# A change to a kernel

A Trainium2 kernel in raw Bass. Each change is traced through the code before it is run; then its result is given, and at the end why.

## The inputs

From the reference program:

~~~python
D_MODEL = 1024
BATCH = 1
SEQ = 1024
DEPTH = 2
GRID_W = 64
CTX_LEN = 256
N_MIXERS = 3
Q_BLOCK = 128
ROPE_THETA = 10000.0
NORM_EPS = 1e-6
GQA_HEAD_DIM = 128
GQA_HEADS = D_MODEL // GQA_HEAD_DIM
GQA_KV_HEADS = GQA_HEADS // 4
GQA_GROUP = GQA_HEADS // GQA_KV_HEADS
GQA_WIDTH = GQA_HEADS * GQA_HEAD_DIM
GQA_KV_WIDTH = GQA_KV_HEADS * GQA_HEAD_DIM
GQA_PROJ = 2 * GQA_WIDTH + 2 * GQA_KV_WIDTH
NA_HEAD_DIM = 64
NA_HEADS = D_MODEL // NA_HEAD_DIM
NA_WIDTH = NA_HEADS * NA_HEAD_DIM
NA_KH = 8
NA_KW = 16
NA_PROJ = 4 * NA_WIDTH
MLA_HEADS = 8
MLA_Q_LORA = 512
MLA_KV_LORA = 256
MLA_NOPE = 128
MLA_ROPE = 64
MLA_V = 128
MLA_WIDTH = MLA_HEADS * MLA_V
MLA_PROJ = MLA_Q_LORA + MLA_KV_LORA + MLA_ROPE + MLA_WIDTH
kernel_name = 'hybrid_gqa_natten_mla_prefix_dit'
_drawn_inputs = setup_inputs
def setup_inputs(seed: int = 0) -> dict:
    key = jax.random.key(seed)
    ks = jax.random.split(key, 24)
    f32 = jnp.float32
    D = D_MODEL
    n_a = len(range(0, DEPTH, N_MIXERS))
    n_b = len(range(1, DEPTH, N_MIXERS))
    n_c = len(range(2, DEPTH, N_MIXERS))
    def dense(k, shape):
        return jax.random.normal(k, shape, f32) * shape[-2] ** -0.5
    def gain(k, shape):
        return 1.0 + 0.05 * jax.random.normal(k, shape, f32)
    return {
        'x': jax.random.normal(ks[0], (BATCH, SEQ, D), f32),
        'c': jax.random.normal(ks[1], (BATCH, D), f32),
        'ctx': jax.random.normal(ks[2], (BATCH, CTX_LEN, D), f32),
        'c_ctx': jax.random.normal(ks[3], (D,), f32),
        'mod_w': 0.5 * dense(ks[4], (DEPTH, D, 3 * D)),
        'mod_b': 0.01 * jax.random.normal(ks[5], (DEPTH, 3 * D), f32),
        'norm_g': gain(ks[6], (DEPTH, D)),
        'final_g': gain(ks[7], (D,)),
        'ga_w_in': dense(ks[8], (n_a, D, GQA_PROJ)),
        'ga_q_g': gain(ks[9], (n_a, GQA_HEAD_DIM)),
        'ga_k_g': gain(ks[10], (n_a, GQA_HEAD_DIM)),
        'ga_w_out': dense(ks[11], (n_a, GQA_WIDTH, D)),
        'na_w_in': dense(ks[12], (n_b, D, NA_PROJ)),
        'na_rpb': 0.1 * jax.random.normal(ks[13], (n_b, NA_HEADS, 2 * NA_KH - 1, 2 * NA_KW - 1), f32),
        'na_w_out': dense(ks[14], (n_b, NA_WIDTH, D)),
        'mla_w_in': dense(ks[15], (n_c, D, MLA_PROJ)),
        'mla_q_g': gain(ks[16], (n_c, MLA_Q_LORA)),
        'mla_kv_g': gain(ks[17], (n_c, MLA_KV_LORA)),
        'mla_w_uq': dense(ks[18], (n_c, MLA_Q_LORA, MLA_HEADS * (MLA_NOPE + MLA_ROPE))),
        'mla_w_ukv': dense(ks[19], (n_c, MLA_KV_LORA, MLA_HEADS * (MLA_NOPE + MLA_V))),
        'mla_w_out': dense(ks[20], (n_c, MLA_WIDTH, D)),
    }
def setup_inputs(seed=0):
    import zlib
    import numpy as np
    out = dict(_drawn_inputs(seed))
    spreads = {}
    factors = {'ctx': 3.382, 'mod_b': 8.0, 'norm_g': 8.0, 'ga_q_g': 8.0, 'ga_k_g': 8.0, 'na_rpb': 8.0}
    for name, (base, spread) in spreads.items():
        noise = np.random.default_rng([zlib.crc32(name.encode()), seed]).standard_normal(out[name].shape)
        drawn = base * np.exp(spread * noise) if base else spread * noise
        out[name] = __import__('jax').numpy.asarray(drawn.astype(out[name].dtype))
    for name, factor in factors.items():
        out[name] = (out[name] * factor).astype(out[name].dtype)
    return out
~~~

## The kernel

This version passes the check below. Parts that the changes do not touch are left out, as marked.

~~~python
from contextlib import ExitStack, contextmanager
import numpy as np
import concourse.bass as bass
from concourse import mybir
ALU = mybir.AluOpType
ACT = mybir.ActivationFunctionType
F32 = mybir.dt.float32
F32R = mybir.dt.float32r
AX = mybir.AxisListType.X
P = 128
D = 1024
KT = D // P
NCTX, NLAT = 256, 1024
T = NCTX + NLAT
TT = T // P
CT = NCTX // P
GRID_W = 64
EPS = 1e-6
THETA = 10000.0
HD = 128
QH, KVH = 8, 2
# ... lines 22 to 30 left out
ALL_CHUNKS = [(0, NCTX), (NCTX, 512), (NCTX + 512, 512)]
LAT_CHUNKS = [(NCTX, 512), (NCTX + 512, 512)]
def rope_tables():
    nf = HD // 4
    inv = (np.float32(THETA) ** (-np.arange(nf, dtype=np.float32) / np.float32(nf))).astype(np.float32)
# ... lines 36 to 39 left out
    cos, sin = np.ones((HD, T), np.float32), np.zeros((HD, T), np.float32)
    sign = np.where((np.arange(HD) // nf) % 2 == 0, -1.0, 1.0).astype(np.float32)[:, None]
    cos[:, NCTX:], sin[:, NCTX:] = np.cos(ang), np.sin(ang) * sign
# ... lines 43 to 59 left out
class Core:
# ... lines 61 to 65 left out
    def sb(self, name, shape, dt=F32):
        size = int(np.prod(shape[1:])) * 4
        size = (size + 63) // 64 * 64
        for r in self.free:
            if r[0] + size <= r[1]:
                at = r[0]
                r[0] += size
                return self.nc.alloc_sbuf_tensor_at(name, shape, dt, offset=at)
        raise ValueError(f"{name}: {size} bytes in {self.free}")
    def ps(self, name, shape):
        return self.stack.enter_context(self.nc.psum_tensor(name, shape, F32))
    def sem(self, name):
        self.sems.append(self.nc.alloc_semaphore(name=name))
        return self.sems[-1]
# ... lines 80 to 88 left out
        for sem in old:
# ... lines 90 to 105 left out
class NormSteps:
    PARTS = [(0, NCTX, 1), (NCTX, NLAT, 0)]
    def __init__(self, c, consts, l, xt, hi, lo, mod, sums):
        self.consts, self.l, self.xt, self.hi, self.lo, self.mod, self.sums = consts, l, xt, hi, lo, mod, sums
        self.t_ = c.sb(f"scaled{l}", [P, 2, T])
        self.root, self.inv = c.sb(f"root{l}", [P, TT]), c.sb(f"inv{l}", [P, TT])
        self.rb = c.ps(f"rb{l}", [P, 3, 512])
        self.summed, self.rooted, self.recd, self.spread = (
            c.sem(f"{x}{l}") for x in ("summed", "rooted", "recip_done", "inv_spread"))
        self.scaled, self.his, self.los = (c.sem(f"{x}{l}") for x in ("scaled", "h_hi", "h_lo"))
    def roots(self, act):
        act.wait_ge(self.summed, 1)
        act.activation(self.root[:, :], self.sums, ACT.Sqrt, bias=self.consts["eps"][:, :],
                       scale=1.0 / D).then_inc(self.rooted, 1)
    def reciprocals(self, dve):
        dve.wait_ge(self.rooted, 1)
        dve.reciprocal(self.inv[:, :], self.root[:, :]).then_inc(self.recd, 1)
    def spread_inverses(self, pe):
        pe.wait_ge(self.recd, 1)
        for t in range(TT):
            at = t * P + (512 - NCTX if t >= CT else 0)
            last = pe.transpose(self.rb[:, at // 512, at % 512:at % 512 + P],
                                self.inv[:, t:t + 1].broadcast_to([P, P]), self.consts["ident"][:, :])
        last.then_inc(self.spread, 1)
    def high_parts(self, act):
        for k in range(KT):
            for j, (a, n, s) in enumerate(self.PARTS):
                act.wait_ge(self.scaled, 2 * k + j + 1)
                act.activation(self.hi[:, k, a:a + n], self.t_[:, k % 2, a:a + n], ACT.Identity,
                               bias=self.mod[:, self.l, k, s:s + 1]).then_inc(self.his, 1)
    def scale_and_low(self, dve, midway=lambda: None):
        rb = self.rb[:, :, :].rearrange("p a n -> p (a n)")
        def low(k):
            for j, (a, n, s) in enumerate(self.PARTS):
# ... lines 140 to 144 left out
        for k in range(KT):
            for j, (a, n, s) in enumerate(self.PARTS):
                if k >= 2:
                    dve.wait_ge(self.los, 2 * (k - 2) + j + 1)
                dve.scalar_tensor_tensor(out=self.t_[:, k % 2, a:a + n], in0=self.xt[:, k, a:a + n],
                                         scalar=self.mod[:, self.l, 8 + k, s:s + 1],
                                         in1=rb[:, 512 * j:512 * j + n],
# ... lines 152 to 157 left out
class FirstWeights:
# ... lines 159 to 161 left out
    def load(self, sp):
        sp.dma_start(self.wbuf[0][:, :, :], self.w[:, self.col0:self.col0 + 256]
                     .rearrange("(k p) n -> p k n", p=P)).then_inc(self.loaded, 16)
# ... lines 165 to 171 left out
PIECES = 3 * KT
class ModSteps:
    def __init__(self, c, io, consts, l, mod, cols, cs, slots, turn):
        self.io, self.consts, self.l, self.mod, self.cols, self.cs, self.turn = io, consts, l, mod, cols, cs, turn
# ... lines 176 to 178 left out
        self.mps = c.ps(f"mps{l}", [P, 2, 512])
        self.loaded = [c.sem(f"wmod_loaded{l}_{i}") for i in range(slots)]
        self.mm, self.rows, self.colst, self.colsd, self.gains = (c.sem(f"{x}{l}") for x in (
            "mod_mm", "mod_rows_done", "mod_turned", "mod_cols_done", "mod_gains"))
    def load(self, sp, pieces=range(PIECES)):
        for n in pieces:
            j, k = n // KT, n % KT
            if n >= self.slots:
                sp.wait_ge(self.mm, n - self.slots + 1)
            sp.dma_start(self.w[n % self.slots][:, :], self.io["mod_w"][self.l, k * P:(k + 1) * P, j * D:(j + 1) * D]
                         ).then_inc(self.loaded[n % self.slots], 16)
    def product(self, pe, n):
        j, k = n // KT, n % KT
        if j and k == 0:
            pe.wait_ge(self.rows, j)
        pe.wait_ge(self.loaded[n % self.slots], 16 * (n // self.slots + 1))
        for b in range(2):
            last = pe.matmul(self.mps[0:2, b, :], self.cs[:, k:16:KT],
                             self.w[n % self.slots][:, b * 512:(b + 1) * 512],
                             start=(k == 0), stop=(k == KT - 1))
        last.then_inc(self.mm, 1)
        if k == KT - 1:
            pe.wait_ge(self.rows, j + 1)
            if j:
                pe.wait_ge(self.colsd, j)
            for m in range(KT):
                last = pe.transpose(self.turn[:, 2 * m:2 * m + 2], self.mrow[:, m * P:(m + 1) * P],
                                    self.consts["ident"][0:2, 0:2])
            last.then_inc(self.colst, 1)
    def vectors(self, dve, j):
        l, mod, cols = self.l, self.mod, self.cols
        dve.wait_ge(self.mm, (j + 1) * KT)
        dve.tensor_copy(self.mrow[:, :].rearrange("p (j n) -> p j n", j=2), self.mps[0:2, :, :]).then_inc(self.rows, 1)
        dve.wait_ge(self.colst, j + 1)
        at = 24 * l + KT * j
        dve.tensor_tensor(mod[:, l, KT * j:KT * (j + 1), :], self.turn.rearrange("p (j s) -> p j s", s=2),
                          cols[:, at:at + KT].unsqueeze(2).broadcast_to([P, KT, 2]), ALU.add).then_inc(self.colsd, 1)
        dve.wait_ge(self.colsd, j + 1)
        if j == 1:
            for s in range(2):
                dve.scalar_tensor_tensor(out=mod[:, l, 8:16, s], in0=mod[:, l, 8:16, s], scalar=1.0,
                                         in1=cols[:, 48 + 8 * l:56 + 8 * l], op0=ALU.add,
                                         op1=ALU.mult).then_inc(self.gains, 1)
def prologue(c, io, consts, xt, hi, lo, mod, cols, first):
    nc = c.nc
    ident, ones, cs = consts["ident"], consts["ones"], consts["silu_cols"]
    with c.scope(AREA_MID):
        small = c.ps("small", [P, 512])
        sums, sq = c.sb("x_sums", [P, TT]), c.sb("x_squares", [P, D])
# ... lines 228 to 230 left out
        norm = NormSteps(c, consts, 0, xt, hi, lo, mod, sums[:, :])
        with c.place((AREA_MID[1] - 20, AREA_MID[1]), AREA_STAGE):
            vectors = ModSteps(c, io, consts, 0, mod, cols, cs, 7, small[:, 256:256 + 2 * KT])
        with c.place(AREA_H):
            xin = c.sb("xin", [P, TT, D])
        tps = c.ps("tps", [P, 2, 512])
        cst, cst0 = c.sem("const_ready"), c.sem("const_zeroed")
        s_vec, s_x = c.sem("vec_loaded"), [c.sem(f"x_loaded{t}") for t in range(TT)]
        silu, csd, stored, vt = c.sem("silu_done"), c.sem("cs_done"), c.sem("xt_stored"), c.sem("vec_turned")
        turned = c.sem("turned")
        taken = [c.sem("first_half_taken"), c.sem("second_half_taken")]
        with c.block() as block:
            @block.gpsimd
            def _(pool):
                pool.memset(ones[:, :], 1.0).then_inc(cst, 1)
                pool.memset(ident[:, :], 0.0).then_inc(cst0, 1)
                pool.memset(consts["eps"][:, :], EPS).then_inc(cst, 1)
                pool.wait_ge(cst0, 1)
                pool.affine_select(out=ident[:, :], in_=ident[:, :], compare_op=ALU.not_equal, fill=1.0,
# ... lines 250 to 253 left out
            def _(sp):
# ... lines 255 to 260 left out
                for t in range(TT):
                    src = io["ctx"][0, t * P:(t + 1) * P] if t < CT else io["x"][0, (t - CT) * P:(t - CT + 1) * P]
                    sp.dma_start(xin[:, t, :], src).then_inc(s_x[t], 16)
                vectors.load(sp)
                first.load(sp)
                for half in taken:
                    sp.wait_ge(half, TT)
# ... lines 268 to 270 left out
            def _(pe):
                pe.wait_ge(cst, 3)
                pe.wait_ge(silu, 1)
                pe.transpose(small[:, 64:80], vec[0:16, :], ident[0:16, 0:16])
                pe.transpose(small[:, 80:146], vec2[0:66, :], ident[0:66, 0:66]).then_inc(vt, 1)
                for t in range(TT):
                    pe.wait_ge(s_x[t], 16)
                    for b in range(2):
                        if t:
                            pe.wait_ge(taken[b], t)
                        for k in range(4):
                            last = pe.transpose(tps[:, b, k * P:(k + 1) * P],
                                                xin[:, t, (4 * b + k) * P:(4 * b + k + 1) * P], ident[:, :])
                        last.then_inc(turned, 1)
                pe.wait_ge(csd, 2)
                norm.spread_inverses(pe)
                for n in range(PIECES):
                    vectors.product(pe, n)
            @block.scalar
            def _(act):
                act.wait_ge(s_vec, 16 * 6)
                act.activation(vec[0:16, :], vec[0:16, :], ACT.Silu).then_inc(silu, 1)
                for t in range(TT):
                    act.wait_ge(turned, 2 * t + 1)
                    act.copy(xt[:, 0:4, t * P:(t + 1) * P],
# ... lines 296 to 298 left out
                    act.activation(sq[:, :], xin[:, t, :], ACT.Square, accum_out=sums[:, t:t + 1]).then_inc(squared, 1)
                act.wait_ge(squared, TT)
                act.sem_inc(norm.summed, 1)
                norm.roots(act)
                norm.high_parts(act)
            @block.vector
            def _(dve):
# ... lines 306 to 308 left out
                for t in range(TT):
                    dve.wait_ge(turned, 2 * t + 2)
                    dve.tensor_copy(xt[:, 4:8, t * P:(t + 1) * P],
                                    tps[:, 1, :].rearrange("p (k q) -> p k q", k=4)).then_inc(taken[1], 1)
                norm.reciprocals(dve)
                vectors.vectors(dve, 0)
                vectors.vectors(dve, 1)
                dve.wait_ge(vectors.gains, 2)
                norm.scale_and_low(dve, lambda: vectors.vectors(dve, 2))
def normalise(c, io, consts, l, xt, hi, lo, mod, first):
    with c.scope(AREA_MID):
        sums = c.ps(f"sums{l}", [P, 512])
        norm = NormSteps(c, consts, l, xt, hi, lo, mod, sums[:, 0:TT])
        sq, acc = c.sb(f"sq{l}", [P, 2, T]), c.sb(f"sq_sum{l}", [P, T])
        stored, sqd, added = c.sem(f"x_stored{l}"), c.sem(f"x_squared{l}"), c.sem(f"squares_added{l}")
        with c.block() as block:
# ... lines 325 to 328 left out
            def _(sp):
                first.load(sp)
# ... lines 331 to 333 left out
            def _(pe):
                pe.wait_ge(added, KT)
                for t in range(TT):
                    last = pe.matmul(norm.sums[:, t:t + 1], acc[:, t * P:(t + 1) * P], consts["ones"][:, :],
                                     start=True, stop=True)
                last.then_inc(norm.summed, 1)
                norm.spread_inverses(pe)
            @block.scalar
            def _(act):
                for k in range(KT):
                    if k >= 2:
                        act.wait_ge(added, k - 1)
                    act.activation(sq[:, k % 2, :], xt[:, k, :], ACT.Square).then_inc(sqd, 1)
                norm.roots(act)
                norm.high_parts(act)
            @block.vector
            def _(dve):
                for k in range(KT):
                    dve.wait_ge(sqd, k + 1)
                    if k:
                        dve.wait_ge(added, k)
                        dve.tensor_tensor(acc[:, :], acc[:, :], sq[:, k % 2, :], ALU.add).then_inc(added, 1)
                    else:
                        dve.tensor_copy(acc[:, :], sq[:, 0, :]).then_inc(added, 1)
                norm.reciprocals(dve)
                norm.scale_and_low(dve)
def project(c, tag, w, col0, pairs, hi, lo, wbuf, chunks, func=None, scale=1.0, dest=None, dram=None,
# ... lines 361 to 365 left out
    with c.scope(AREA_STAGE):
        ps = c.ps(f"pp{tag}", [P, 2, 3, 512])
# ... lines 368 to 372 left out
        lanes = [(j, a, n, sum(m for _, m in chunks[:j])) for j, (a, n) in enumerate(chunks)]
        with c.block() as block:
# ... lines 375 to 406 left out
            def _(act):
                if not residual:
                    act.sem_inc(out_done, 2)
                def high(i, s):
                    act.wait_ge(loaded, 16 * i + 16)
                    act.copy(whi[:, :, s * P:(s + 1) * P], raw[:, :, s * P:(s + 1) * P]).then_inc(w_hi, 1)
                def out(i, s):
# ... lines 414 to 419 left out
                    for j, a, n, o in lanes:
# ... lines 421 to 424 left out
                        last = act.activation(to, ps[:, s, j, 0:n], func, scale=scale)
# ... lines 426 to 436 left out
            def _(dve):
# ... lines 438 to 445 left out
                def add(i, s):
# ... lines 447 to 449 left out
                    for j, a, n, o in lanes:
                        dve_gate = gate[:, bass.ds(16 + 2 * i + s, 1), 1 if a < NCTX else 0]
                        last = dve.scalar_tensor_tensor(
                            out=dst[:, m, a:a + n].rearrange("p a n -> p (a n)"), in0=ps[:, s, j, 0:n],
# ... lines 454 to 471 left out
            def _(pe):
                with pe.Fori(0, pairs) as i:
                    for s in range(2):
                        pe.wait_ge(w_lo, 2 * i + s + 1)
                        pe.wait_ge(out_done, 2 * i + s + 1)
                        for j, a, n, o in lanes:
                            for k in range(KT):
                                ws = slice(s * P, (s + 1) * P)
                                acc = ps[:, s, j, 0:n]
# ... lines 481 to 485 left out
def project_values(c, tag, w, col0, blocks, hi, lo, bufs, ahead, dest=None, split=None):
# ... lines 487 to 489 left out
    with c.scope():
        ps = c.ps(f"pv{tag}", [P, 2, 512])
# ... lines 492 to 500 left out
        with c.block() as block:
            @block.sync
            def _(sp):
                def body(i, b, last):
                    src, at = ahead if last else (w, col0 + 256 * i + 256)
                    sp.wait_ge(w_lo, i + 1)
                    sp.dma_start(bufs[(b + 1) % B][0][:, :, :], src[:, bass.ds(at, 256)]
# ... lines 508 to 510 left out
            def _(act):
                def body(i, b, last):
                    raw, whi, _ = bufs[(b + 1) % B]
                    if B > 1:
                        act.wait_ge(loaded, 16 * i + 16)
                        act.wait_ge(out_lo, TT * i + 2)
                        act.copy(whi[:, :, :], raw[:, :, :]).then_inc(w_hi, 1)
                    if split:
                        for t in range(TT):
                            act.wait_ge(mm, TT * i + t + 1)
                            act.copy(split[0][:, t, :], ps[:, t % 2, 0:256]).then_inc(out_hi, 1)
                    if B == 1:
                        act.wait_ge(loaded, 16 * i + 16)
                        act.wait_ge(mm, TT * i + TT)
                        act.copy(whi[:, :, :], raw[:, :, :]).then_inc(w_hi, 1)
                rounds(act, body)
            @block.vector
            def _(dve):
                dve.sem_inc(w_lo, 1)
                dve.sem_inc(out_lo, 2)
                def body(i, b, last):
                    raw, whi, wlo = bufs[(b + 1) % B]
                    def low():
                        dve.wait_ge(w_hi, i + 1)
                        dve.tensor_tensor(wlo[:, :, :], raw[:, :, :], whi[:, :, :], ALU.subtract).then_inc(w_lo, 1)
                    for t in range(TT):
                        if B > 1 and t == TT // 2:
                            low()
                        if split:
                            dve.wait_ge(out_hi, TT * i + t + 1)
                            dve.tensor_tensor(split[1][:, t, :], ps[:, t % 2, 0:256], split[0][:, t, :],
                                              ALU.subtract).then_inc(out_lo, 1)
                        else:
                            dve.wait_ge(mm, TT * i + t + 1)
                            dve.tensor_copy(dest[:, t, bass.ds(i * 256, 256)], ps[:, t % 2, 0:256]).then_inc(out_lo, 1)
                    if B == 1:
                        low()
                rounds(dve, body)
            @block.tensor
            def _(pe):
                def body(i, b, last):
                    _, whi, wlo = bufs[b]
                    pe.wait_ge(w_lo, i + 1)
                    for t in range(TT):
                        pe.wait_ge(out_lo, TT * i + t + 1)
                        acc = ps[:, t % 2, 0:256]
                        for k in range(KT):
                            tok = slice(t * P, (t + 1) * P)
                            pe.matmul(acc, hi[:, k, tok], whi[:, k, :], start=(k == 0), stop=False)
                            pe.matmul(acc, hi[:, k, tok], wlo[:, k, :], start=False, stop=False)
                            last_mm = pe.matmul(acc, lo[:, k, tok], whi[:, k, :], start=False, stop=(k == KT - 1))
                        last_mm.then_inc(mm, 1)
                rounds(pe, body)
def norm_and_rotate(c, io, consts, mod, cols, qk, khi, klo):
    nc = c.nc
    N = QH + KVH
# ... lines 567 to 583 stand in the diff
            if m in POOL_SIN:
                eng.wait_ge(sinp, POOL_SIN.index(m) + 1)
            else:
                eng.wait_ge(sind, m + 1 - sum(x < m for x in POOL_SIN))
        with c.block() as block:
            @block.sync
            def _(sp):
                sp.dma_start(cos[:, :], io["cos"]).then_inc(tabs, 16)
                sp.dma_start(sin[:, :], io["sin"]).then_inc(tabs, 16)
                vectors.load(sp, range(6))
                for m in range(N):
                    sp.wait_ge(normed, 2 * (m + 1))
                    if m >= 3:
                        sp.wait_ge(done, m - 2)
                    for b in range(4):
# ... lines 599 to 654 stand in the diff
                        dve.tensor_tensor(rot[:, m % 3, :], rot[:, m % 3, :], sin[:, :], ALU.mult).then_inc(sind, 1)
                    dve.wait_ge(cosd, m + 1)
                    wait_sin(dve, m)
                    dve.tensor_tensor(qk[:, m, :], cq[:, m % 3, :], rot[:, m % 3, :], ALU.add).then_inc(done, 1)
# ... lines 659 to 666 stand in the diff
                    bank = rb[:, :, :].rearrange("p a n -> p (a n)")
                    for a, n, at in ((0, NCTX, 0), (NCTX, NLAT, 512)):
# ... lines 669 to 691 stand in the diff
                    if m >= 3:
                        pool.wait_ge(done, m - 2)
                    pool.tensor_tensor(cq[:, m % 3, :], qk[:, m, :], cos[:, :], ALU.mult).then_inc(cosd, 1)
                    if m - 1 in POOL_SIN:
                        times_sin(m - 1)
GQA_TILES = [(NCTX + P * j, T) for j in range(NLAT // P)] + [(P * j, NCTX) for j in range(CT)]
GQA_N = len(GQA_TILES)
GQA_GROUPS = GQA_N // 2
S_RING = 5
def key_chunks(p):
    n = GQA_TILES[p % GQA_N][1]
    return [(a, min(512, n - a)) for a in range(0, n, 512)]
CHUNKS_BEFORE = [sum(len(key_chunks(q)) for q in range(p)) for p in range(GQA_N + 1)]
CHUNKS = CHUNKS_BEFORE[-1]
def chunk_no(p, k):
    return CHUNKS_BEFORE[p % GQA_N] + k + (p // GQA_N) * CHUNKS
def score_bank(p, k):
    return (3 * (p % GQA_N) + k) % S_RING
def bank_user_before(p, k):
    q, j = p, k
    while True:
        j -= 1
        if j < 0:
            q -= 1
            j = len(key_chunks(q)) - 1
        if score_bank(q, j) == score_bank(p, k):
            return chunk_no(q, j)
def at_least(eng, sem, per, h, no):
    if isinstance(h, int) and per * h + no + 1 <= 0:
        return
    eng.wait_ge(sem, h * per + (no + 1))
def grouped_attention(c, io, consts, qk, khi, klo, vhi, vlo):
    nc = c.nc
    with c.scope(AREA_H, (AREA_QKV[1], AREA_W[1])):
        qhi, qlo = c.sb("qhi", [P, T], F32R), c.sb("qlo", [P, T], F32R)
        prob = c.sb("prob", [P, 5, T])
        pthi = c.sb("pthi", [P, 2, TT, 256], F32R)
        ptlo = c.sb("ptlo", [P, 2, TT, 256], F32R)
        cthi = c.sb("cthi", [P, CT, 256], F32R)
        ctlo = c.sb("ctlo", [P, CT, 256], F32R)
        g = c.sb("gate_in", [P, T])
        inv = c.sb("inv_sums", [P, 256])
        mx, sums = c.sb("mx", [P, 5, 3]), c.sb("sums", [P, GQA_N, 3])
        nm, tot, rec = c.sb("nm", [P, 5]), c.sb("tot", [P, GQA_N]), c.sb("rec", [P, GQA_N])
        S, TB, O = c.ps("S", [P, S_RING, 512]), c.ps("TB", [P, 2, 512]), c.ps("O", [P, 512])
        q_hi, q_lo = c.sem("gq_hi"), c.sem("gq_lo")
        qkd, mxd, nmd, expd = c.sem("g_scores"), c.sem("g_max"), c.sem("g_negmax"), c.sem("g_exp")
        totd, recd, gated, invd = c.sem("g_total"), c.sem("g_recip"), c.sem("g_gated"), c.sem("g_inv")
# ... lines 740 to 755 left out
        Q0, Q1, QC = (NCTX, 512), (NCTX + 512, 512), (0, NCTX)
# ... lines 757 to 764 left out
        with c.block() as block:
            @block.sync
            def _(sp):
                def load(h):
                    at_least(sp, gated, GQA_GROUPS, h, -1)
                    sp.dma_start(g[:, :], io["gd"][bass.ds(h, 1), :, :].rearrange("a p n -> p (a n)")).then_inc(gl, 16)
                load(0)
                for head in range(NH):
                    src = bass.AP(tensor=io["bias"].tensor, offset=head * BIAS_ROWS * BIAS_W,
# ... lines 774 to 777 left out
                with sp.Fori(1, QH) as h:
                    load(h)
                sp.wait_ge(skewed, 16 * NH)
            @block.tensor
            def _(pe):
# ... lines 783 to 793 left out
                def turn(h, p, k):
# ... lines 795 to 798 left out
                    for b in range(n // P):
                        last = pe.transpose(TB[:, no % 2, b * P:(b + 1) * P],
                                            prob[:, p % 5, a + b * P:a + (b + 1) * P], consts["ident"][:, :])
                    last.then_inc(td, 1)
                def product(h, kv, gr, second, k):
                    q = (2 * gr + 1) % GQA_N
                    if q < 8:
                        blocks = [[range(0), range(0, 2), range(2, 5)], [range(5, 7), range(7, 9), range(9, 10)]][second][k]
                    else:
                        blocks = [[range(0), range(0), range(0, 1)], [range(0), range(0), range(1, 2)]][second][k]
                    if 0 in blocks:
                        at_least(pe, lod, CHUNKS, h, chunk_no(2 * gr + 1, len(key_chunks(q)) - 1))
                        at_least(pe, recd, GQA_GROUPS, h, gr)
                        at_least(pe, od, GQA_GROUPS, h, gr - 1)
                        for s in range(2):
                            pe.transpose(O[:, 256 + s * P:256 + (s + 1) * P],
                                         rec[:, q - 1 + s:q + s].broadcast_to([P, P]), consts["ident"][:, :])
                    n = GQA_TILES[q][1] // P
                    hi, lo = (cthi, ctlo) if q >= 8 else (pthi[:, (q // 2) % 2, :, :], ptlo[:, (q // 2) % 2, :, :])
                    for t in blocks:
                        vs = slice(kv * HD, (kv + 1) * HD)
                        pe.matmul(O[:, 0:256], vhi[:, t, vs], hi[:, t, :], start=(t == 0), stop=False)
                        pe.matmul(O[:, 0:256], vhi[:, t, vs], lo[:, t, :], start=False, stop=False)
                        last = pe.matmul(O[:, 0:256], vlo[:, t, vs], hi[:, t, :], start=False, stop=(t == n - 1))
                        if t == n - 1:
                            last.then_inc(pvd, 1)
                def body(h, kv, kvp, tail=False):
                    prev = kvp is not None
                    for p in range(TAIL - 1 if tail else GQA_N):
# ... lines 828 to 830 left out
                        for k in range(3):
                            if k < len(turns):
                                turn(h, q, k)
                            if k < len(chunks):
                                scores(h, kv, p, k)
                            if live(gr, prev, tail):
                                product(h, kvp if gr < 0 else kv, gr, p % 2, k)
                runs(pe, body, lambda h, kv: body(h, kv, kv, tail=True))
            @block.vector
            def _(dve):
# ... lines 841 to 849 left out
                def reciprocal(h, gr):
                    q = (2 * gr) % GQA_N
                    n = len(key_chunks(q))
                    at_least(dve, expd, CHUNKS, h, chunk_no(2 * gr + 1, n - 1))
                    dve.tensor_reduce(tot[:, q:q + 2], sums[:, q:q + 2, 0:n], AX, ALU.add).then_inc(totd, 1)
                    at_least(dve, totd, GQA_GROUPS, h, gr)
                    dve.reciprocal(rec[:, q:q + 2], tot[:, q:q + 2]).then_inc(recd, 1)
# ... lines 857 to 864 left out
                def out(h, gr):
# ... lines 866 to 868 left out
                    dve.tensor_copy(inv[:, :], O[:, 256:512]).then_inc(invd, 1)
                    at_least(dve, invd, GQA_GROUPS, h, gr)
                    dve.tensor_tensor(qk[:, bass.ds(head, 1), tok:tok + 256].rearrange("p a n -> p (a n)"),
                                      O[:, 0:256], inv[:, :], ALU.mult).then_inc(od, 1)
                def body(h, kv, kvp, tail=False):
                    prev = kvp is not None
                    for p in range(TAIL if tail else GQA_N):
# ... lines 876 to 887 left out
                        if p % 2 == 1 and live((p - 3) // 2, prev, tail):
                            reciprocal(h, (p - 3) // 2)
                runs(dve, body, lambda h, kv: body(h, kv, kv, tail=True))
            @block.scalar
            def _(act):
                def q_high(h, piece, no, user, users_head):
                    a, n = piece
                    at_least(act, qkd, CHUNKS, users_head, user)
                    act.copy(qhi[:, a:a + n], qk[:, bass.ds(h, 1), a:a + n].rearrange("p a n -> p (a n)")).then_inc(q_hi, 1)
                def exps(h, p, k):
# ... lines 898 to 901 left out
                    act.activation(prob[:, p % 5, a:a + n], S[:, score_bank(p, k), 0:n], ACT.Exp,
                                   bias=nm[:, p % 5:p % 5 + 1],
                                   accum_out=sums[:, p % GQA_N, k:k + 1]).then_inc(expd, 1)
                def high(h, p, k):
# ... lines 906 to 911 left out
                    act.copy(hi[:, a // P:(a + n) // P, :],
# ... lines 913 to 961 left out
NA_TILES = 2 * (NLAT // P)
NA_GROUPS = NA_TILES // 2
# ... lines 964 to 970 left out
def neighbourhood_attention(c, io, consts, vraw):
    nc = c.nc
    NE, NM = len(END_SLOTS), len(MID_SLOTS)
    with c.scope(AREA_H, (120, AREA_W[1])):
        q2, k2, g2 = c.sb("q2", [P, NLAT]), c.sb("k2", [P, T]), c.sb("g2", [P, NLAT])
# ... lines 976 to 978 left out
        ka, kb = c.sb("k_split", [P, 2, T], F32R), c.sb("k_swapped", [P, 2, T], F32R)
        vs = c.sb("v_split", [P, 2, TT, P], F32R)
# ... lines 981 to 985 left out
        sums, rec = c.sb("nsums", [P, NA_TILES, 2]), c.sb("nrec", [P, NA_TILES])
        tot = c.sb("ntot", [P, 2])
        S, TB, O = c.ps("nS", [P, 2, 2, 512]), c.ps("nTB", [P, 2, 512]), c.ps("nO", [P, 2, 512])
# ... lines 989 to 992 left out
        bmd, zero = c.sem("n_bias_masked"), c.sem("n_zeroed")
        qkd, mxd, nmd, expd, totd, recd = (c.sem(x) for x in (
# ... lines 995 to 998 left out
        SPL, N, G = 6, NA_TILES, NA_GROUPS
        PAIRS = NH // 2
        def rows(s, lo):
            top = (s == 0) != lo
            return slice(0, 64) if top else slice(64, 128)
        def pt(p):
            gr = (p % N) // 2 % 4
# ... lines 1006 to 1012 left out
        def ctx_block(p):
            return 6 if (p % N) // 2 % 4 in (1, 2) else 4
# ... lines 1015 to 1022 left out
        with c.block() as block:
            @block.sync
            def _(sp):
# ... lines 1026 to 1035 left out
                def bias_in(i, s):
                    at_least(sp, mxd, N, i, 8 * s - 9)
# ... lines 1038 to 1067 left out
            def _(pe):
                def scores(i, p):
# ... lines 1070 to 1073 left out
                    at_least(pe, expd, 2 * N, i, 2 * (p - 2) + 1)
                    q = qs[:, s, j * P:(j + 1) * P]
                    loc = NCTX + r0 * GRID_W
                    out = [(S[:, p % 2, 1, 0:256], 0, NCTX), (S[:, p % 2, 0, 0:512], loc, 512)]
# ... lines 1078 to 1083 left out
                def turn(i, p, k):
                    at_least(pe, lod, 2 * N, i, 2 * p + k - 2)
                    if k == 0:
                        at_least(pe, expd, 2 * N, i, 2 * p + 1)
                    for b in range(4 if k == 0 else 2):
                        a = k * 576 + b * P
                        last = pe.transpose(TB[:, k, b * P:(b + 1) * P], prob[:, p % 4, a:a + P], consts["ident"][:, :])
                    if k and is_mid(p % NJ):
                        last = pe.transpose(TB[0:64, 1, 256:384], prob[:, p % 4, 512:576], consts["ident"][:, :])
                    last.then_inc(td, 1)
                def product(i, gr, second):
                    s = (gr % G) // 4
                    if not second:
                        at_least(pe, lod, 2 * N, i, 2 * (2 * gr + 1) + 1)
                        at_least(pe, recd, G, i, gr)
                        at_least(pe, od, G, i, gr - 2)
                        if gr % 4 == 0:
                            at_least(pe, lod_, SPL, i, 3 * s + 2)
                        for r in range(2):
                            at = (2 * gr + r) % N
                            pe.transpose(O[:, gr % 2, 256 + r * P:256 + (r + 1) * P],
                                         rec[:, at:at + 1].broadcast_to([P, P]), consts["ident"][:, :])
                    hi, lo, _ = pt(2 * gr)
                    nloc = 6 if gr % 4 in (1, 2) else 4
                    keys = [(b, nloc + b) for b in range(CT)] + [(CT + group_base(gr) + b, b) for b in range(nloc)]
                    cut = len(keys) // 2
                    for n in range(cut, len(keys)) if second else range(cut):
                        v, b = keys[n]
                        pe.matmul(O[:, gr % 2, 0:256], vs[:, s, v, :], hi[:, b, :], start=(n == 0), stop=False)
                        last = pe.matmul(O[:, gr % 2, 0:256], vs[:, s, v, :], lo[:, b, :], start=False,
                                         stop=(n == len(keys) - 1))
                    if second:
                        last.then_inc(pvd, 1)
                def body(i, first, last, tail=False):
                    prev = not first
                    for p in range(TAIL - 1 if tail else N):
                        q, gr = p - 2, (p - 4) // 2
                        turns = live(q, prev, tail)
                        if turns:
                            turn(i, q, 0)
                        if not tail:
                            scores(i, p)
                        if turns:
                            turn(i, q, 1)
                        if live(gr, prev, tail):
                            product(i, gr, p % 2 == 1)
                pe.wait_ge(zero, 4)
# ... lines 1131 to 1138 left out
            def parts(i, s, what):
                src, hi, lo = rows(s, False), rows(s, False), rows(s, True)
# ... lines 1141 to 1147 left out
            def _(act):
                def split(i, s, what):
                    if what == 0:
                        at_least(act, ql, 16, i, 15)
                        at_least(act, qkd, N, i, 8 * s + 7 - N)
# ... lines 1153 to 1157 left out
                    act.copy(hi, v).then_inc(hid_, 1)
                def exps(i, p):
                    at_least(act, nmd, N, i, p)
# ... lines 1161 to 1163 left out
                    act.activation(pr, pr, ACT.Exp, bias=b, accum_out=sums[:, p % N, 0:1]).then_inc(expd, 1)
                    act.activation(prob[:, p % 4, 576:832], S[:, p % 2, 1, 0:256], ACT.Exp, bias=b,
                                   accum_out=sums[:, p % N, 1:2]).then_inc(expd, 1)
                def high(i, p, k):
                    at_least(act, td, 2 * N, i, 2 * p + k)
                    hi, _, hs = pt(p)
                    if k == 0:
                        at_least(act, pvd, G, i, p // 2 - 4)
                        b = first_block(p)
                        act.copy(hi[:, b:b + 4, hs], TB[:, 0, :].rearrange("p (b q) -> p b q", q=P)).then_inc(hid, 1)
                    else:
                        b = ctx_block(p)
                        if is_mid(p % NJ):
                            act.copy(hi[0:64, first_block(p) + 4, hs], TB[0:64, 1, 256:384])
                        act.copy(hi[:, b:b + 2, hs], TB[:, 1, 0:256].rearrange("p (b q) -> p b q", q=P)).then_inc(hid, 1)
                def fold(i, gr):
# ... lines 1180 to 1182 left out
                    act.copy(half[rows(s, False), :], O[rows(s, True), gr % 2, 0:256]).then_inc(halfd, 1)
                def body(i, first, last, tail=False):
                    prev = not first
                    for p in range(TAIL if tail else N):
# ... lines 1187 to 1198 left out
                act.wait_ge(zero, 4)
# ... lines 1200 to 1204 left out
            def _(dve):
                def biggest(i, p):
# ... lines 1207 to 1210 left out
                    at_least(dve, qkd, N, i, p)
                    at_least(dve, td, 2 * N, i, 2 * (p - 4) + 1)
# ... lines 1213 to 1227 left out
                def reciprocal(i, gr):
                    q = (2 * gr) % N
                    at_least(dve, expd, 2 * N, i, 2 * (2 * gr + 1) + 1)
                    dve.tensor_reduce(tot[:, :], sums[:, q:q + 2, :], AX, ALU.add).then_inc(totd, 1)
                    at_least(dve, totd, G, i, gr)
                    dve.reciprocal(rec[:, q:q + 2], tot[:, :]).then_inc(recd, 1)
# ... lines 1234 to 1274 left out
            def _(pool):
                for t in (pm_hi, pm_lo):
                    for gq in range(2):
                        last = pool.memset(t[:, gq, :, :].rearrange("p b q -> p (b q)").bitcast(F32), 0.0)
                        last.then_inc(zero, 1)
# ... lines 1280 to 1285 left out
                def mask(i, s):
# ... lines 1287 to 1290 left out
                    pool.tensor_tensor(be[:, s, :, :], be[:, s, :, :],
                                      mc[:, :].unsqueeze(1).broadcast_to([P, NE, GRID_W]), ALU.add).then_inc(bmd, 1)
# ... lines 1293 to 1329 left out
def split_tiles(c, tag, hi, lo, width, first, src=None, dram=None):
    nc = c.nc
    with c.scope(AREA_MID):
# ... lines 1333 to 1336 left out
        with c.block() as block:
# ... lines 1338 to 1349 left out
            def _(act):
                for k in range(KT):
                    if dram is not None:
                        act.wait_ge(il[k % 2], 16 * (k // 2) + 16)
                    act.copy(hi[:, k, T - width:], part(k)).then_inc(h, 1)
            @block.vector
            def _(dve):
                for k in range(KT):
                    dve.wait_ge(h, k + 1)
                    dve.tensor_tensor(lo[:, k, T - width:], part(k), hi[:, k, T - width:], ALU.subtract).then_inc(l, 1)
def finish(c, io, consts, xt):
    nc = c.nc
    LT = NLAT // P
    with c.scope(AREA_H):
        fg = c.sb("final_gain", [P, D])
        xo, sq = c.sb("x_out", [P, 2, D]), c.sb("x_sq", [P, D])
        ss, rt, rc = c.sb("ss", [P, LT]), c.sb("rt", [P, LT]), c.sb("rc", [P, LT])
        ps = c.ps("fps", [P, 2, 2, 512])
# ... lines 1368 to 1370 left out
        with c.block() as block:
            @block.sync
            def _(sp):
                sp.dma_start(fg[:, :], io["final_g"].rearrange("(a d) -> a d", a=1).broadcast_to([P, D])).then_inc(fgl, 16)
# ... lines 1375 to 1389 left out
            def _(act):
                for t in range(LT):
# ... lines 1392 to 1397 left out
                    act.activation(rt[:, t:t + 1], ss[:, t:t + 1], ACT.Sqrt, bias=consts["eps"][:, :],
                                   scale=1.0 / D).then_inc(rd, 1)
            @block.vector
            def _(dve):
                dve.wait_ge(fgl, 16)
                for t in range(LT):
                    dve.wait_ge(rd, t + 1)
                    dve.reciprocal(rc[:, t:t + 1], rt[:, t:t + 1]).then_inc(rcd, 1)
# ... lines 1406 to 1411 left out
def backbone(nc, io, stop=None):
    with ExitStack() as stack:
        c = Core(nc, stack)
        with c.scope(AREA_CONST):
            consts = {"ident": c.sb("ident", [P, P]), "ones": c.sb("ones", [P, 1]), "eps": c.sb("eps", [P, 1]),
# ... lines 1417 to 1472 left out
def kernel(**inputs):
# ... lines 1474 to 1485 left out
    for name, a in arrays.items():
# ... lines 1487 to 1489 left out
        io[name] = nc.dram_tensor(f"in_{name}", a.shape, _mybir.dt.from_np(a.dtype), kind="ExternalInput").ap()
    io["out"] = nc.dram_tensor("out", (1, NLAT, D), F32, kind="ExternalOutput").ap()
# ... lines 1492 to 1494 left out
~~~

## The check

Each version is built for the chip and then run in the instruction-level simulator with its race detector on. The run must end, and the outputs must be finite and agree with the reference within bounds. A version can fail by a data race, a semaphore race, a deadlock, NaN or inf, wrong values, a read of memory that it has not written, or a refusal by the build. The simulator fills memory that was never written with NaN and refuses most reads of bytes that still belong to an earlier tile.

## Change 1, to the kernel above

~~~diff
--- before.py
+++ after.py
@@ -567,17 +567,18 @@
     POOL_SIN = (2, 5, 8)
     with c.scope(AREA_H):
         sq = c.sb("qsq", [P, 2, T])
-        root, inv = c.sb("q_root", [P, N, TT]), c.sb("q_inv", [P, N, TT])
+        sel, rows = c.sb("selector", [P, 2 * N - 1]), c.sb("sum_rows", [N, T])
+        root, inv = c.sb("q_root", [P, TT, N]), c.sb("q_inv", [P, TT, N])
         cos, sin = c.sb("cos", [P, T]), c.sb("sin", [P, T])
         rot = c.sb("rot", [P, 3, T])
         cq = c.sb("q_cos", [P, 3, T])
-        sums = c.ps("qsums", [P, 2, 512])
         rb = c.ps("q_inv_spread", [P, 3, 512])
-        turn = c.ps("mod_turn", [P, 512])
+        turn = c.ps("turned", [P, 512])
         with c.place((170, 199)):
             vectors = ModSteps(c, io, consts, 1, mod, cols, consts["silu_cols"], 6, turn[:, 0:2 * KT])
         swapped = [c.sem(f"swapped{s}") for s in range(3)]
         tabs, sqd, summed, rooted, recd = (c.sem(x) for x in ("tables_in", "qsq_done", "qsummed", "qrooted", "qrecip"))
+        zero, selected, copied, columns = (c.sem(x) for x in ("sel_zeroed", "sel_ready", "sum_rows_taken", "sums_turned"))
         gsc, spread, normed, cosd, sind, sinp, done, khd, kld = (c.sem(x) for x in (
             "qgain", "spread_done", "normed", "cos_done", "sin_done", "sin_done_pool", "rotated", "k_hi", "k_lo"))
         def wait_sin(eng, m):
@@ -599,56 +600,53 @@
                         f = b ^ 1
                         sp.dma_start(rot[32 * b:32 * b + 32, m % 3, :],
                                      qk[32 * f:32 * f + 32, m, :]).then_inc(swapped[m % 3], 16)
-                    if 3 <= m <= 8:
-                        vectors.load(sp, range(6 + 3 * (m - 3), 9 + 3 * (m - 3)))
+                    vectors.load(sp, range(6 + 2 * m, min(8 + 2 * m, PIECES)))
             @block.scalar
             def _(act):
-                def roots(pair):
-                    act.wait_ge(summed, 2 * pair + 2)
-                    act.activation(root[:, 2 * pair:2 * pair + 2, :].rearrange("p m t -> p (m t)"),
-                                   sums[:, pair % 2, 0:2 * TT], ACT.Sqrt, bias=consts["eps"][:, :],
-                                   scale=1.0 / HD).then_inc(rooted, 1)
                 for m in range(N):
                     if m >= 2:
                         act.wait_ge(summed, m - 1)
                     act.activation(sq[:, m % 2, :], qk[:, m, :], ACT.Square).then_inc(sqd, 1)
-                    if m % 2 == 0 and m:
-                        roots(m // 2 - 1)
-                roots(N // 2 - 1)
+                act.wait_ge(summed, N)
+                act.copy(rows[:, 0:NCTX], rb[0:N, 0, 0:NCTX]).then_inc(copied, 1)
+                act.copy(rows[:, NCTX:], rb[0:N, 1:3, :].rearrange("p a n -> p (a n)")).then_inc(copied, 1)
+                act.wait_ge(columns, 1)
+                act.activation(root[:, :, :].rearrange("p t m -> p (t m)"), turn[:, P:P + TT * N], ACT.Sqrt,
+                               bias=consts["eps"][:, :], scale=1.0 / HD).then_inc(rooted, 1)
                 for m in range(KVH):
                     act.wait_ge(done, QH + m + 1)
                     act.copy(khi[:, m, :], qk[:, QH + m, :]).then_inc(khd, 1)
             @block.tensor
             def _(pe):
                 def spread_head(m):
-                    pe.wait_ge(recd, m // 2 + 1)
+                    pe.wait_ge(recd, 1)
                     if m:
                         pe.wait_ge(normed, 2 * m)
                     for t in range(TT):
                         at = t * P + (512 - NCTX if t >= CT else 0)
                         last = pe.transpose(rb[:, at // 512, at % 512:at % 512 + P],
-                                            inv[:, m, t:t + 1].broadcast_to([P, P]), consts["ident"][:, :])
+                                            inv[:, t, m:m + 1].broadcast_to([P, P]), consts["ident"][:, :])
                     last.then_inc(spread, 1)
-                for m in range(N + 4):
-                    if m < N:
-                        pe.wait_ge(sqd, m + 1)
-                        if m >= 4 and m % 2 == 0:
-                            pe.wait_ge(rooted, m // 2 - 1)
-                        for t in range(TT):
-                            at = (m % 2) * TT + t
-                            last = pe.matmul(sums[:, m // 2 % 2, at:at + 1], sq[:, m % 2, t * P:(t + 1) * P],
-                                             consts["ones"][:, 0:1], start=True, stop=True)
-                        last.then_inc(summed, 1)
-                    if m >= 4:
-                        spread_head(m - 4)
-                    if m >= 6:
-                        for n in range(3 * (m - 6), 3 * (m - 6) + 3):
-                            vectors.product(pe, n)
+                pe.wait_ge(selected, 1)
+                for m in range(N):
+                    pe.wait_ge(sqd, m + 1)
+                    for j, (a, n) in enumerate(ALL_CHUNKS):
+                        last = pe.matmul(rb[0:N, j, 0:n], sel[:, N - 1 - m:2 * N - 1 - m],
+                                         sq[:, m % 2, a:a + n], start=(m == 0), stop=(m == N - 1))
+                    last.then_inc(summed, 1)
+                pe.wait_ge(copied, 2)
+                for t in range(TT):
+                    last = pe.transpose(turn[:, P + t * N:P + (t + 1) * N], rows[:, t * P:(t + 1) * P],
+                                        consts["ident"][0:N, 0:N])
+                last.then_inc(columns, 1)
+                for n in range(6):
+                    vectors.product(pe, n)
+                for m in range(N):
+                    spread_head(m)
+                    for n in range(6 + 2 * m, min(8 + 2 * m, PIECES)):
+                        vectors.product(pe, n)
             @block.vector
             def _(dve):
-                def reciprocals(pair):
-                    dve.wait_ge(rooted, pair + 1)
-                    dve.reciprocal(inv[:, 2 * pair:2 * pair + 2, :], root[:, 2 * pair:2 * pair + 2, :]).then_inc(recd, 1)
                 def finish(m):
                     if m not in POOL_SIN:
                         dve.wait_ge(swapped[m % 3], 64 * (m // 3 + 1))
@@ -659,8 +657,8 @@
                 dve.tensor_scalar(cols[:, 64:65], cols[:, 64:65], HD ** -0.5, None, ALU.mult).then_inc(gsc, 1)
                 dve.wait_ge(gsc, 1)
                 dve.wait_ge(tabs, 32)
-                reciprocals(0)
-                reciprocals(1)
+                dve.wait_ge(rooted, 1)
+                dve.reciprocal(inv[:, :, :], root[:, :, :]).then_inc(recd, 1)
                 for m in range(N):
                     dve.wait_ge(spread, m + 1)
                     g = 64 if m < QH else 65
@@ -669,23 +667,24 @@
                         dve.scalar_tensor_tensor(out=qk[:, m, a:a + n], in0=qk[:, m, a:a + n],
                                                  scalar=cols[:, g:g + 1], in1=bank[:, at:at + n],
                                                  op0=ALU.mult, op1=ALU.mult).then_inc(normed, 1)
-                    if m in (4, 7):
-                        vectors.vectors(dve, m // 7)
-                    if m % 2 == 0 and m // 2 + 2 < N // 2:
-                        reciprocals(m // 2 + 2)
+                    if m in (0, 4):
+                        vectors.vectors(dve, m // 4)
                     if m >= 2:
                         finish(m - 2)
+                vectors.vectors(dve, 2)
                 finish(N - 2)
                 finish(N - 1)
                 for m in range(KVH):
                     dve.wait_ge(khd, m + 1)
                     dve.tensor_tensor(klo[:, m, :], qk[:, QH + m, :], khi[:, m, :], ALU.subtract).then_inc(kld, 1)
-                vectors.vectors(dve, 2)
             @block.gpsimd
             def _(pool):
                 def times_sin(m):
                     pool.wait_ge(swapped[m % 3], 64 * (m // 3 + 1))
                     pool.tensor_tensor(rot[:, m % 3, :], rot[:, m % 3, :], sin[:, :], ALU.mult).then_inc(sinp, 1)
+                pool.memset(sel[:, :], 0.0).then_inc(zero, 1)
+                pool.wait_ge(zero, 1)
+                pool.memset(sel[:, N - 1:N], 1.0).then_inc(selected, 1)
                 pool.wait_ge(tabs, 32)
                 for m in range(N):
                     pool.wait_ge(normed, 2 * (m + 1))
~~~

### Trace

1. The diff in order.
   - Allocations: `sums` (2 PSUM banks) goes. `sel` [128, 19] and `rows` [10, 1280] arrive. `root` and `inv` change from [P, N, TT] to [P, TT, N]. `turn` gets a new name. Four semaphores arrive: `zero`, `selected`, `copied`, `columns`.
   - Sync: the weight loads per head become `range(6 + 2 * m, min(8 + 2 * m, PIECES))`.
   - Scalar: `roots(pair)` goes; two copies out of `rb` and one Sqrt over `turn[:, P:P + TT * N]` replace it.
   - Tensor: sums accumulate in `rb[0:N, j, 0:n]`, ten transposes go into `turn`, six products follow, then a loop of `spread_head(m)` and up to two products.
   - Vector: one reciprocal; `vectors.vectors` moves to m = 0, m = 4 and after the loop.
   - Gpsimd: two memsets of `sel`.

2. Space. The visible tiles are `sq`, `cos`, `sin`, `rot`, `cq` at 10 × 5120 = 51200 bytes, plus 5120 for `rows`, 128 for `sel` and two of 448. The bounds of AREA_H are left out, so the total against the limit cannot be formed. `prologue` places `xin` at 40960 bytes there, which alone does not settle it. PSUM shrinks: `rb` 3 banks, `turn` 1, `mps` 2, so 6 of 8.

3. Does the selector pick the right row? N = 10 and the ones stand in column 9. For m = 0 the slice is 9:19, so the ones are its column 0. For m = 5 it is 4:14, ones at column 5. For m = 9 it is 0:10, ones at column 9. Output partition m gets the sum of squares of head m, and the other rows get zero added. `pool.memset(sel[:, :], 0.0).then_inc(zero, 1)` is followed by `pool.wait_ge(zero, 1)` before the second memset, and the tensor queue waits for `selected`. All 19 columns are written before the read.

4. Accumulation. Each chunk j has its own bank, with 256, 512 and 512 columns, and `start=(m == 0)`. The Trainium skill says a starting matmul clears the bits of its whole bank for the quadrants written; only one group is open in each bank, so interleaving three groups does no harm. `sq` reuse: for m = 2 the scalar queue waits `summed` ≥ 1, meaning the matmuls on slot 0 have completed. That order holds for each later m.

5. The scalar copies. `act.wait_ge(summed, N)` precedes both reads of `rb[0:N, ...]`. The copied columns are 0:256 and 2 × 512 = 1024, exactly the written ones. Scalar may read PSUM and write SBUF. The transposes wait `copied` ≥ 2, take [10, 128] slices with a 10 × 10 identity, and write columns 128 + 10t to 128 + 10t + 10, ending at 228 of 512. The Sqrt waits `columns` ≥ 1. Its result is laid out (t, m), which matches `root[:, :, :]` and the read `inv[:, t, m:m + 1]`.

6. Could the tensor queue write the `turn` bank while the scalar engine reads it? The next tensor write there is the transpose in `product` when k = 7, first at n = 7. That stands after `spread_head(0)`, which waits `recd`; the reciprocal waits `rooted`, incremented by the Sqrt itself. The bank is free by then. The same chain orders the writes of `spread_head(0)` into `rb` after the copies, and `pe.wait_ge(copied, 2)` does so directly.

7. Load and product counts, with 6 slots and 24 pieces. Pieces 0 to 5 are loaded at the start. At m = 0 sync loads 6 and 7, waiting `mm` ≥ 1 and 2; products 0 to 5 precede the spread loop, so both are met. At m = 4 it loads 14 and 15, waiting `mm` ≥ 9 and 10, reached by products up to 13. At m = 8 it loads 22 and 23. At m = 9 the range is 24 to 24, empty. Piece numbers agree on both queues.

8. The turning points are n = 7, 15 and 23, where `product` runs `pe.wait_ge(self.rows, j + 1)` after incrementing `mm`. For n = 7, at m = 0: tensor waits `rows` ≥ 1. Vector, after `normed` of head 0, runs `vectors.vectors(dve, 0)`: it waits `mm` ≥ 8, copies and increments `rows`. Loads 6 and 7 need only `normed` ≥ 2. Progress follows, and `colst` then releases the vector queue.

9. For n = 15, at m = 4: tensor has finished `spread_head(4)`, runs 14 and 15, then waits `rows` ≥ 2. Vector at m = 4 has passed `spread` ≥ 5 and runs `vectors.vectors(dve, 1)`, waiting `mm` ≥ 16. Sync at m = 4 needs `done` ≥ 2, and `finish(0)` and `finish(1)` ran at m = 2 and 3. This too goes through.

10. For n = 23: which trip holds it? `range(6 + 2 * m, min(8 + 2 * m, PIECES))` at m = 8 is 22, 23. So the tensor queue, after `spread_head(8)`, runs product 22 and product 23. Here j = 2 and k = 7, so it waits `rows` ≥ 3. `spread_head(9)` stands behind that wait in program order. Who raises `rows` to 3? Only `vectors(dve, j)` increments it, once per call, and the calls before the end of the loop are j = 0 and j = 1. The third, `vectors.vectors(dve, 2)`, stands after `for m in range(N)`.

11. The vector loop's trip m = 9 begins with `dve.wait_ge(spread, m + 1)`, `spread` ≥ 10. The tenth increment comes from `spread_head(9)`. Vector therefore waits for `spread` 10 while tensor waits for `rows` 3, and each increment stands behind the other's wait. No other engine touches either semaphore: the printed scalar, sync and gpsimd code only waits on `normed`, `done`, `swapped` and their own.

12. Could timing avoid it? `rows` is 2 after vector's trip 4 and stays 2, so the wait at n = 23 cannot pass on any schedule. Before that point vector reaches trip 9: trip 8 calls `finish(6)`, whose swaps and sine products were issued for head 6. The prior version called `vectors.vectors(dve, 2)` last, but there its products 21 to 23 came at m = 13, after `spread_head(9)`. The new order moves them ahead of it.

13. Remaining places. `finish` for head 2 needs `sinp` 1, given by gpsimd on its trip 3, already passed by vector's trip 4. `bank` and `normed` counts are unchanged. No earlier race or unwritten read appears in the printed lines.

14. Weighing. The cycle between `rows` ≥ 3 on tensor and `spread` ≥ 10 on vector is certain on every schedule. The space total in AREA_H stays open, a smaller risk. The forecast is that the kernel hangs in `norm_and_rotate` with eight of ten heads' product trips done and head 9 never spread.

Verdict before the run: it deadlocks (chance of passing: 3 in 100).

### Result

The version deadlocked.

~~~text
DeadlockException: Deadlock detected!
simulate(): machine quiescent with 10 timeline(s) still parked — deadlock:
  Core 0: PE waits for DVE, DVE waits for PE.
  The program has branches, so an instruction said to be still to come may never run.
  Core 0: PE is stuck at I-2005 (EventSemaphore, just before kernel.py:205): mod_rows_done1 (Sem174) is 2 and must be >= 3. DVE I-2112 (TensorCopy, kernel.py:211) would add 1, but comes 5 instructions after I-2104, where DVE is stuck.
  Core 0: DVE is stuck at I-2104 (TensorScalarPtr, kernel.py:667): spread_done (Sem191) is 9 and must be >= 10. PE I-2025 (Matmult, kernel.py:627) would add 1, but comes 19 instructions after I-2005, where PE is stuck.
  Core 0: ACT is stuck at I-1747 (TensorCopy, kernel.py:618): rotated (Sem196) is 7 and must be >= 9. DVE I-2110 (TensorTensor, kernel.py:656) would add 1, but comes 4 instructions after I-2104, where DVE is stuck; 2 more instructions would add to it.
  Core 0: PL is stuck at I-2163 (EventSemaphore, just before kernel.py:693): normed (Sem192) is 18 and must be >= 20. DVE I-2104 (TensorScalarPtr, kernel.py:667) would add 1, but DVE is stuck at it; 1 more instruction would add to it.
  Core 
~~~

## Trying a fix

Steps 10 and 11 found this fault: PE is stuck with `mod_rows_done1` at 2 of 3, DVE with `spread_done` at 9 of 10. `vectors.vectors(dve, 2)` belongs in DVE's trip m = 8, opposite product 23. ACT's and PL's lines only follow; the message is cut after them.

~~~diff
--- before.py
+++ after.py
@@ -668,9 +668,8 @@
                                                  scalar=cols[:, g:g + 1], in1=bank[:, at:at + n],
                                                  op0=ALU.mult, op1=ALU.mult).then_inc(normed, 1)
-                    if m in (0, 4):
+                    if m in (0, 4, 8):
                         vectors.vectors(dve, m // 4)
                     if m >= 2:
                         finish(m - 2)
-                vectors.vectors(dve, 2)
                 finish(N - 2)
                 finish(N - 1)
~~~

In trip 8 the vector queue will wait for `mm` 24. Pieces 22 and 23 need `normed` 18, `done` 6 and `mm` 17 and 18, all reached earlier, so product 23 arrives, `rows` becomes 3 and the tensor queue goes on to `spread_head(9)`. `finish(6)` moves behind this but feeds nothing it needs. The run already got past the allocations. What remains is a race or wrong value in the last head or a later phase, a small risk. Chance of passing: 92 in 100.

The patched version passed the check.

The run confirms that the patched version completes with outputs in bounds; it was not run on a chip. The patch cures the fault: the third call is moved, not dropped, and each wait stays. It gives up `finish(6)` running ahead of that handshake, since the vector queue now waits there for product 23. Issuing products 22 and 23 after `spread_head(9)` would be another place to mend; no run tried it.

## Why change 1 failed

Each queue meets its waits in program order, so two increments that each stand behind their own queue's wait for the other never arrive. That shows in the code and in the message. Before the change, the last products stood behind the last spread, which let the vector queue leave its loop first. The Trainium skill's hang-debugging page counts an unsatisfiable set of semaphore waits as a cause of hangs, so a chip would hang too (not run).

The trace in hindsight. The forecast was right, by the true cause. Steps 10 and 11 decided it, and step 12 excluded escape by timing.

Step 11 is false in "only waits on `normed`, `done`, `swapped` and their own": scalar also waits on tensor's `summed` and `columns`, and sync's `load` waits on `mm`. The part that matters, that none of them increments `rows` or `spread`, holds.

Step 12 is false where it counts a sine product for head 6 as issued before `finish(6)`: 6 is not in `POOL_SIN`, so `finish(6)` itself waits for the swap and does that product. Neither needs product 23 or `spread_head(9)`, so vector still reaches trip 9.

Step 13 is false in "already passed by vector's trip 4": nothing orders the Pool multiply before that trip. `finish(2)` is safe through `wait_sin`, which waits for `sinp` at 1.

Step 2's open space total is settled, since the failing version built and the patched version passed. The bounds of AREA_H stayed on left-out lines. The runs showed no second fault.

To carry over. When work shared between two queues is moved into another loop trip, list for each handshake the trip in which each queue waits and signals, through the last trip, and check that no signal stands behind a wait that can pass only once that same signal has been given, whether directly or through the waits of other queues.
